# A change to a kernel

A Trainium2 kernel in raw Bass. Each change is traced through the code before it is run; then its result is given, and at the end why.

## The inputs

From the reference program:

~~~python
D_MODEL = 1024
BATCH = 1
SEQ = 256
DEPTH = 2
HEAD_DIM = 128
MOBA_HEADS = 4
RET_HEADS = 4
MOBA_BLOCK = 256
MOBA_TOPK = 3
MOBA_QCHUNK = 32
RET_CHUNK = 128
CONV_WIDTH = 3
PEER_HEADS = 8
PEER_NKEYS = 128
PEER_NEXPERTS = PEER_NKEYS * PEER_NKEYS
PEER_TOPK = 16
PEER_DKEY = 256
PEER_TOKCHUNK = 128
ROPE_THETA = 10000.0
EPS = 1e-6
N_EVEN = (DEPTH + 1) // 2
N_ODD = DEPTH // 2
MOBA_W = MOBA_HEADS * HEAD_DIM
RET_W = RET_HEADS * HEAD_DIM
EVEN_SPLITS = (MOBA_W, MOBA_W, MOBA_W, RET_W, RET_W, RET_W, RET_W)
EVEN_IN = sum(EVEN_SPLITS)
EVEN_OUT_IN = MOBA_W + RET_W
DEPTH_2 = 1
N_META = 16
BLOCK = 128
PAD_FRONT = BLOCK - N_META
HEAD_DIM_2 = 64
FOX_HEADS = 8
SWA_Q_HEADS = 8
SWA_KV_HEADS = 2
WINDOW = 128
N_BUCKETS = 32
MAX_DISTANCE = 128
D_FF = 2816
NEG = -1e30
FORGET_BIAS_INIT = 2.0
FOX_W = FOX_HEADS * HEAD_DIM_2
SWA_QW = SWA_Q_HEADS * HEAD_DIM_2
SWA_KVW = SWA_KV_HEADS * HEAD_DIM_2
D_IN = 3 * FOX_W + FOX_HEADS + SWA_QW + 2 * SWA_KVW + 2 * D_MODEL
def setup_inputs(seed=0):
    out = dict(first_inputs(seed))
    for name, value in second_inputs(seed + 1).items():
        if name != "x":
            out[name + "_2"] = value
    return out
def setup_inputs(seed=0):
    import zlib
    import numpy as np
    out = dict(_drawn_inputs(seed))
    spreads = {}
    factors = {'norm_ffn': 4.555,
     'forget_bias_2': 38.912,
     'fox_q_norm_2': 3.734,
     'fox_k_norm_2': 4.102,
     'swa_q_norm_2': 5.887,
     'swa_k_norm_2': 5.759,
     'swa_sinks_2': 8.0}
    for name, (base, spread) in spreads.items():
        noise = np.random.default_rng([zlib.crc32(name.encode()), seed]).standard_normal(out[name].shape)
        drawn = base * np.exp(spread * noise) if base else spread * noise
        out[name] = __import__('jax').numpy.asarray(drawn.astype(out[name].dtype))
    for name, factor in factors.items():
        out[name] = (out[name] * factor).astype(out[name].dtype)
    return out
~~~

## The kernel

This version passes the check below. Parts that the changes do not touch are left out, as marked.

~~~python
from contextlib import ExitStack
import numpy as np
import concourse.bass as bass
from concourse import mybir
ALU = mybir.AluOpType
ACT = mybir.ActivationFunctionType
AX = mybir.AxisListType
F32 = mybir.dt.float32
F32R = mybir.dt.float32r
F16 = mybir.dt.float16
U32 = mybir.dt.uint32
P = 128
D = 1024
K = D // P
S = 256
META = 16
TA = META + S
XS = slice(META, TA)
ALL = slice(0, TA)
NT = S // P
EPS = 1e-6
NEG = -1e30
HEADS = 4
RING = 4
AHEAD = 2
HELD = 40
HALF = 64
NKEYS = 128
# ... lines 29 to 32 left out
CHUNKS = NKEYS
FF = 2816
FC = FF // P
# ... lines 36 to 41 left out
EVEN_ITEMS = [("proj", 0)]
# ... lines 43 to 55 left out
MOBA_ITEMS = attention_items(HEADS * NT)
RET_ITEMS = [("inner", 0), ("inner", 1), ("outer", 0), ("inner", 2), ("outer", 1), ("gate", 0), ("inner", 3), ("outer", 2), ("gate", 1), ("outer", 3)]
RET_ITEMS += [("mean", j) for j in range(HEADS)] + [("gate", 2), ("gate", 3)]
ODD_ITEMS = [(kind, c) for c in range(K) for kind in ("cgate", "value", "bgate")]
FFN_ITEMS = [(kind, c) for c in range(FC) for kind in ("ffgate", "ffup")]
# ... lines 61 to 73 left out
BRANCH_ITEMS = [(kind, c) for c in range(K) for kind in ("foxout", "swaout")]
SEGMENTS = [("up", None, 0, 24), ("upcoef", None, 24, 16), ("pair", 0, 40, 40), ("pair", 40, 80, 8),
# ... lines 76 to 81 stand in the diff
    if _j == 5:
        QUERY_ITEMS.append(("rstd", 0))
# ... lines 84 to 87 left out
SLOTS_OF = {"up": 1, "upcoef": 1, "pair": 2, "down": 1}
STAGES = [("norm0", 1), ("even", len(EVEN_ITEMS)), ("ret", len(RET_ITEMS)), ("moba", len(MOBA_ITEMS)),
# ... lines 90 to 102 stand in the diff
W0 = {}
_n = 0
for _name, _count in STAGES:
    W0[_name] = _n
# ... lines 107 to 109 left out
    def linear(name, items, kinds, array, first=0):
        base[name] = len(slots)
        n = first
        for i, (kind, j) in enumerate(items):
# ... lines 114 to 131 left out
        for x, (kind, e, h, steps) in enumerate(SEGMENTS):
# ... lines 133 to 152 left out
SLOTS, SLOT0 = plan_slots()
# ... lines 154 to 169 left out
        self.sem, self.n = sem, 0
    def up(self):
        self.n += 1
        return 1
def build(nc, a):
    with ExitStack() as ctx:
        def sb(name, shape, dt=F32):
            return ctx.enter_context(nc.sbuf_tensor(name, shape, dt))
        def sem(name):
            return ctx.enter_context(nc.semaphore(name))
        stream = sb("stream", [P, K, TA])
        normed_parts = [sb(f"normed_{x}", [P, K * TA + P - META], F32R) for x in ("hi", "lo")]
        normed_hi, normed_lo = [x[:, 0:K * TA].rearrange("p (k t) -> p k t", k=K) for x in normed_parts]
        ring = sb("ring", [P, RING, D])
        ring_hi = sb("ring_hi", [P, RING, D], F32R)
# ... lines 185 to 190 stand in the diff
        sub_keys = desk[:, 0:16 * NKEYS].rearrange("p (h e) -> p h e", e=NKEYS)
        rows = desk[:, :].bitcast(F16).rearrange("p (b e t) -> p b e t", b=3, t=4)
        last = product[:, :, :].rearrange("p b t -> p (b t)").bitcast(F16).rearrange("p (e t) -> p e t", t=4)
        hot_second = [rows[:, b, 0:P, :] for b in range(3)] + [rstd[:, 0:2 * P].bitcast(F16).rearrange("p (e t) -> p e t", t=4)]
        hot_first = [rows[:, b, P:P + HALF, :] for b in range(3)] + [last[:, 0:HALF, :]]
        hot_gated = [x.rearrange("p (x e) t -> p x e t", x=2) for x in [rows[:, b, P + HALF:P + 3 * HALF, :] for b in range(3)] + [last[:, HALF:3 * HALF, :]]]
        with nc.sbuf_tensor("gate_b", [P, K, S], F32) as gate_b:
            pass
# ... lines 199 to 204 stand in the diff
        keys4 = sb("keys4", [P, NKEYS, 4], F16)
        small = sb("small", [P, 16])
        ranks = sb("ranks", [P, TOPK, 4], F16)
        with nc.sbuf_tensor("arena", [P, ARENA], F32) as arena:
            pass
        arena_parts = sb("arena_parts", [P, ARENA], F32R)
        acc = ctx.enter_context(nc.psum_tensor("acc", [P, 4, 512], F32))
        work = ctx.enter_context(nc.psum_tensor("work", [P, 4, 512], F32))
        def cst(name, rows=P):
            lo, hi = CONST[name]
            return const[0:rows, lo:hi]
# ... lines 216 to 222 stand in the diff
            at = used.get(group, 0)
            used[group] = at + n
            assert used[group] <= ARENA, group
            v = arena[:, at:at + n]
            names = "abcd"[:len(shape)]
            if len(shape) > 1:
                v = v.rearrange(f"p ({' '.join(names)}) -> p {' '.join(names)}",
                                **{x: s for x, s in zip(names[1:], shape[1:])})
            return v
# ... lines 232 to 246 left out
        cg = view("odd", [2, S])
        u_pad = view("odd", [2, S + 2])
        y_tmp = view("odd", [2, 2, S])
        used["peer"] = HELD * S
        query = view("peer", [16, S])
# ... lines 252 to 268 left out
        coef = arena[:, HELD * S:].rearrange("p (t e) -> p t e", e=HALF)
# ... lines 270 to 275 stand in the diff
        qk2ms = view("mix", [3, TA])
        bias2 = view("mix", [NT, FOXH, TA])
# ... lines 278 to 295 left out
        x_in, early_in, meta_in = sem("x_in"), sem("early_in"), sem("meta_in")
# ... lines 297 to 299 left out
        bank_free = [sem(f"bank_free{b}") for b in range(4)]
        chunk_ready, chunk_used = sem("chunk_ready"), sem("chunk_used")
        hi_ready, lo_ready = sem("hi_ready"), sem("lo_ready")
        squares_ready, plain_ready, lead_ready = sem("squares_ready"), sem("plain_ready"), sem("lead_ready")
        square_used, raw_lead, raw_ready = sem("square_used"), sem("raw_lead"), sem("raw_ready")
        coef_read, hots_used = sem("coef_read"), sem("hots_used")
        stream_block = sem("stream_block")
        normed_ready, stream_ready = sem("normed_ready"), sem("stream_ready")
# ... lines 308 to 315 left out
        ff_ready = sem("ff_ready")
        qksq_ready, qkstd_ready, qk2_ready = sem("qksq_ready"), sem("qkstd_ready"), sem("qk2_ready")
# ... lines 318 to 323 stand in the diff
        stored = sem("stored")
        vec = Tally(sem("vec_step"))
        own = Tally(sem("act_step"))
        def done(w):
            return bank_done[w % 4], w // 4 + 1
        def freed(w):
            return bank_free[w % 4], w // 4 + 1
        def plain(n, k, cols):
            return gate_b[:, k, :] if n in (1, 3) else normed[:, k, cols]
# ... lines 333 to 352 left out
        def product3(pe, out, n, k, hi, lo, start, stop, **more):
            m = n % RING
            w_hi, w_lo = ring_hi[:, m, k * P:(k + 1) * P], ring_lo[:, m, k * P:(k + 1) * P]
            pe.matmul(out, w_hi, hi, start=start, stop=False, **more)
            pe.matmul(out, w_hi, lo, start=False, stop=False, **more)
            return pe.matmul(out, w_lo, hi, start=False, stop=stop, **more)
# ... lines 359 to 366 left out
        def _(sp):
# ... lines 368 to 400 left out
            sp.dma_start(a["out"], stream[:, :, XS]).then_inc(stored, 16)
            sp.wait_ge(stored, 16)
        @block.gpsimd
# ... lines 404 to 412 stand in the diff
                    split_lo(pool, n)
            pool.wait_ge(stream_ready, 5)
            pool.memset(table[:, :], NEG).then_inc(memset_done, 1)
# ... lines 416 to 422 stand in the diff
                             (sinks[:, :], a["sinks"].partition_broadcast(P)),
                             (small[0:FOXH, 4:5], a["forget_bias"])]:
                pool.dma_start(dst, src).then_inc(const2_in, 16)
            pool.wait_ge(table_ready, 2)
            pool.dma_start(a["scratch"].rearrange("q h d -> h q d"),
                           table_out[0:FOXH, :].unsqueeze(1).to_broadcast([FOXH, P, DTAB])).then_inc(table_stored, 16)
# ... lines 429 to 435 left out
        def _(pe):
            def norm(n, cols):
                w = W0[f"norm{n}"]
                wait_bank(pe, w)
                width = cols.stop - cols.start
                if n in SUMMED:
                    pe.wait_ge(square_used, (K - 1) * (SUMMED.index(n) + 1))
# ... lines 443 to 449 stand in the diff
                width = cols.stop - cols.start
                wait_bank(pe, w)
                pe.wait_ge(lo_ready, n + 1)
# ... lines 453 to 465 stand in the diff
                            mm.then_inc(bank_done[(w + x) % 4], 1)
# ... lines 467 to 492 left out
            def even():
                w, n = W0["even"], SLOT0["even"]
# ... lines 495 to 501 stand in the diff
                    elif kind == "rot":
                        pe.wait_ge(*freed(W0["even"] + EVEN_ITEMS.index(("proj", j))))
                        wait_bank(pe, w)
                        pe.matmul(work[:, w % 4, 0:S], cst("rot"), qk1raw[:, j % 2, :], start=True, stop=True).then_inc(bank_done[w % 4], 1)
# ... lines 506 to 568 left out
            def peer(l):
                n = SLOT0[f"query{l}"]
                for i, (kind, j) in enumerate(QUERY_ITEMS):
                    w = W0[f"query{l}"] + i
                    if kind == "query":
                        if j == 0:
                            raw_queries(w, n, l)
                        elif j > 1:
                            project(w, n, slice(0, S), raw_hi, raw_lo)
# ... lines 578 to 584 stand in the diff
                    else:
# ... lines 586 to 593 left out
                def up(n, w, i=0, slots=4, step=1, coef_item=None):
                    pe.wait_ge(bank_free[w % 4], i * step + w // 4)
                    pe.wait_ge(lo_ready, i * slots + (n + 1))
                    for k in range(K):
                        mm = product3(pe, work[:, w % 4, 0:S], n, k, normed_hi[:, k, XS], normed_lo[:, k, XS], k == 0, k == K - 1)
                        if coef_item is not None and k == K // 2 - 1:
                            coefficients(*coef_item, i)
                    mm.then_inc(bank_done[w % 4], 1)
# ... lines 602 to 610 stand in the diff
                    for b in range(2):
                        pe.wait_ge(hots_ready, i * 16 + (2 * count + b + 1))
                        for t in range(4):
                            y = 4 * b + t
                            for x in range(2):
                                at = (2 * count + b) % 4
# ... lines 617 to 623 stand in the diff
                        for t in range(NT):
# ... lines 625 to 650 left out
                    if tail:
# ... lines 652 to 664 stand in the diff
            def mix():
                w0, n = W0["mix"], SLOT0["mix"]
                for i, (kind, j) in enumerate(MIX_ITEMS):
# ... lines 668 to 670 left out
                    if kind == "forget":
                        wait_bank(pe, w)
                        for k in range(K):
                            mm = pe.matmul(work[0:FOXH, w % 4, 0:TA], w_forget[:, k, :], normed[:, k, ALL], start=(k == 0), stop=(k == K - 1))
# ... lines 675 to 681 stand in the diff
                    elif kind == "mean":
                        wait_bank(pe, w)
                        pe.wait_ge(qksq_ready, j + 1)
                        pe.matmul(work[:, w % 4, 0:width], cst("inv_half"), qk2sq[:, j % 3, 0:width], start=True, stop=True).then_inc(bank_done[w % 4], 1)
# ... lines 686 to 726 left out
            def attend():
# ... lines 728 to 730 left out
                for i, (kind, u) in enumerate(ATT_ITEMS):
# ... lines 732 to 753 left out
                    else:
# ... lines 755 to 763 left out
                        for b in range(NT + 1):
                            rows, t = min(P, TA - b * P), max(b - 1, 0)
# ... lines 766 to 778 left out
            linear("evenout", lambda k: normed_hi[:, k, XS], lambda k: normed_lo[:, k, XS], S,
# ... lines 780 to 799 stand in the diff
            def split_to(n):
                while ahead[0] < len(SLOTS) and ahead[0] <= n + AHEAD:
                    split_hi(act, ahead[0])
                    ahead[0] += 1
            def norm(n, cols, written, beside=lambda k: None):
                w = W0[f"norm{n}"]
                width = cols.stop - cols.start
                for k in range(K):
                    if n in SUMMED:
                        break
                    act.wait_ge(*written(k))
                    act.activation(normed[:, k, cols], stream[:, k, cols], ACT.Square).then_inc(squares_ready, 1)
                if n == 0:
# ... lines 813 to 824 stand in the diff
            def split_and_square(name, n, cols, widths=1):
# ... lines 826 to 889 left out
            def peer(l):
# ... lines 891 to 893 left out
                def first_queries(k):
                    if k == 0:
                        split_to(n + 1)
                    elif k in (3, 4):
                        empty(w + k - 3, query[:, k - 3, :], work[:, (w + k - 3) % 4, 0:S])
# ... lines 899 to 904 stand in the diff
                    if kind == "query":
# ... lines 906 to 929 left out
                for x, (kind, e, h, steps) in enumerate(SEGMENTS):
# ... lines 931 to 960 left out
                    else:
# ... lines 962 to 967 stand in the diff
                    if kind == "cgate":
                        w = W0["odd"] + i
                        if c >= 2:
                            act.wait_ge(*freed(W0["odd"] + ODD_ITEMS.index(("value", c - 2))))
                        empty(w, cg[:, c % 2, :], work[:, w % 4, 0:S])
            def feed_forward(x, cols):
# ... lines 974 to 983 stand in the diff
                for i, (kind, j) in enumerate(MIX_ITEMS):
# ... lines 985 to 1036 left out
            def attend():
                w0 = W0["att"]
                def beside(u):
                    if u < UNITS:
                        split_to(SLOT0["gates"] + u // 2)
                    if u < 20 and u % 4 == 0 and u:
                        hold_gates(u // 4 - 1)
                def turn_copy(w, u, i):
                    h, t = u // NT, u % NT
                    if h >= 2:
                        act.wait_ge(*done(w0 + ATT_ITEMS.index(("mix", h - 2))))
                    act.wait_ge(*done(w))
                    act.activation(prob2[:, h % 2, 0:t + 1, t, :], work[:, w % 4, 0:(t + 1) * P].rearrange("p (b q) -> p b q", q=P), ACT.Copy)
                    act.activation(prob2[0:META, h % 2, t + 1, t, :], work[0:META, w % 4, (t + 1) * P:(t + 2) * P], ACT.Copy).then_inc(bank_free[w % 4], 1)
                softmax(ATT_ITEMS, w0, "att", scores2, HEADS * NT, lambda u: META + P * (u % NT + 1) + (0 if u < FOXH * NT else 1), turn_copy, beside)
# ... lines 1052 to 1072 stand in the diff
            mix()
            attend()
# ... lines 1075 to 1080 left out
        def _(dve):
            def step():
                dve.wait_ge(vec.sem, vec.n)
            ahead = [0]
            def split_to(n):
                while ahead[0] < len(SLOTS) and ahead[0] <= n + AHEAD:
                    if not any(ahead[0] in r for r in POOL_SLOTS):
                        split_lo(dve, ahead[0])
                    ahead[0] += 1
            def parts(k, cols, src, ready, hi=normed_hi, lo=normed_lo):
# ... lines 1091 to 1109 stand in the diff
            def even():
                n = SLOT0["even"]
# ... lines 1112 to 1196 left out
            def add_square(n, k, cols):
                width = cols.stop - cols.start
                if n in (1, 3):
                    x = K * (n // 2) + k + 1
                    dve.wait_ge(raw_lead, x)
                    dve.scalar_tensor_tensor(raw_lo[:, k, :], stream[:, k, XS], gains[:, n, k:k + 1], raw_hi[:, k, :].bitcast(F32), ALU.mult, ALU.subtract
# ... lines 1203 to 1209 stand in the diff
            def residual(name, n, cols, scale=1.0, slots=1, squares=None):
                width = cols.stop - cols.start
                for c in range(K):
                    w = W0[name] + c
                    split_to(SLOT0[name] + (c + 1) * slots - 1)
                    dve.wait_ge(*done(w))
# ... lines 1216 to 1242 left out
            def choose(l):
# ... lines 1244 to 1255 left out
                for t in range(NT):
# ... lines 1257 to 1308 left out
                    dve.tensor_reduce(psum8[:, t, 0, :], gate, AX.X, ALU.add).then_inc(vec.sem, vec.up())
                    step()
                    dve.reciprocal(psum8[:, t, 0, :], psum8[:, t, 0, :]).then_inc(vec.sem, vec.up())
                    step()
# ... lines 1313 to 1320 stand in the diff
                    dve.wait_ge(*freed(W0[f"turn{l}"] + t))
                dve.tensor_copy(picks[:, 2, :], gate_rest).then_inc(vec.sem, vec.up())
                step()
                dve.tensor_tensor(picks[:, 3, :], gate_rest, picks[:, 2, :], ALU.subtract).then_inc(vec.sem, vec.up())
                step()
                c0 = l * CHUNKS
                def one_hots(count, tok, h0, w, i, pace=3):
                    for b in range(2):
# ... lines 1329 to 1335 left out
                        first, second = hot_first[at], hot_second[at]
# ... lines 1337 to 1355 left out
                for x, (kind, e, h, steps) in enumerate(SEGMENTS):
# ... lines 1357 to 1390 left out
                    if kind == "upcoef":
# ... lines 1392 to 1403 stand in the diff
                for i, (kind, c) in enumerate(ODD_ITEMS):
                    w = W0["odd"] + i
                    split_to(SLOT0["odd"] + i)
# ... lines 1407 to 1412 stand in the diff
                        dve.tensor_tensor(u_pad[:, b, 2:S + 2], work[:, w % 4, 0:S], cg[:, b, :], ALU.mult).then_inc(bank_free[w % 4], 1)
                        step()
                        dve.wait_ge(*freed(w))
                        dve.tensor_scalar(y_tmp[:, b, 0, :], u_pad[:, b, 0:S], conv[:, 0, c:c + 1], None, ALU.mult).then_inc(vec.sem, vec.up())
                        step()
                        dve.scalar_tensor_tensor(y_tmp[:, b, 1, :], u_pad[:, b, 1:S + 1], conv[:, 1, c:c + 1], y_tmp[:, b, 0, :], ALU.mult, ALU.add).then_inc(vec.sem, vec.up())
# ... lines 1419 to 1424 stand in the diff
                        dve.wait_ge(*freed(w))
                        parts(c, slice(0, S), y_tmp[:, b, 1, :], zy_ready, z2_hi, z2_lo)
            def feed_forward(x, cols):
# ... lines 1428 to 1435 stand in the diff
                        dve.wait_ge(*freed(w))
                        parts(c, cols, ff_hid[:, c % 2, 0:width], ff_ready, ff_hi, ff_lo)
# ... lines 1438 to 1492 left out
            def branch():
                for c in range(K):
# ... lines 1495 to 1498 left out
                    for x in range(2):
                        dve.wait_ge(*done(w + x))
                        dve.tensor_tensor(mix_t[:, b, x, :], work[:, (w + x) % 4, 0:S], gate2[x][:, c, :], ALU.mult).then_inc(bank_free[(w + x) % 4], 1)
                    for x in range(2):
                        dve.wait_ge(*freed(w + x))
                    dve.tensor_tensor(mix_y[:, b, :], mix_t[:, b, 0, :], mix_t[:, b, 1, :], ALU.add).then_inc(vec.sem, vec.up())
# ... lines 1505 to 1510 stand in the diff
                dve.memset(x[:, K * TA:].bitcast(F32), 0.0)
            split_to(-1)
# ... lines 1513 to 1516 left out
            retention()
# ... lines 1518 to 1530 stand in the diff
            mix()
# ... lines 1532 to 1537 left out
def fixed_arrays():
# ... lines 1539 to 1541 left out
    half = P // 2
# ... lines 1543 to 1557 left out
    cols = np.arange(TA)
# ... lines 1559 to 1582 left out
    gains = [x["norm_mix"][0], x["norm_ffn"][0], x["norm_mix"][1], x["norm_ffn"][1], x["final_norm"],
             x["ffn1_norm_2"][0], x["mix_norm_2"][0], x["ffn2_norm_2"][0]]
# ... lines 1585 to 1630 left out
~~~

## The check

Each version is built for the chip and then run in the instruction-level simulator with its race detector on. The run must end, and the outputs must be finite and agree with the reference within bounds. A version can fail by a data race, a semaphore race, a deadlock, NaN or inf, wrong values, a read of memory that it has not written, or a refusal by the build. The simulator fills memory that was never written with NaN and refuses most reads of bytes that still belong to an earlier tile. The race detector takes semaphore waits and drains, with what follows from them, as order. Queue order serves between TensorE's matmuls and transposes, except in the row-tile case below; on another engine it does not order a compute instruction's write after an earlier compute instruction's read, whatever the distance. It also counts as data races, when nothing orders them, two engines on one PSUM bank and 32-partition quadrant, reads included; two matmuls from different row tiles of one tiling mode into one bank and quadrant; and two Pool instructions in which different Q7 cores both read or both write the same 16 partitions, the cores being counted from each operand's start partition. A wait on an engine's compute instruction covers its earlier compute instructions. Most reads of SBUF or PSUM bytes last written under another tensor's name are refused, padding included.

## Change 1, to the kernel above

~~~diff
--- before.py
+++ after.py
@@ -76,6 +76,7 @@
             ("down", 48, None, 16), ("upcoef", None, 88, 16), ("pair", 64, 104, 16), ("pair", 80, 120, 8),
             ("down", 88, None, 32), ("down", 120, None, 8)]
 SUMMED = [1, 3, 6, 7]
+NORMS = [0, 1, 3, 6, 7]
 QUERY_ITEMS = []
 for _j in range(16):
     QUERY_ITEMS.append(("query", _j))
@@ -90,13 +91,13 @@
           ("evenout", K)]
 for _l in range(2):
     if _l == 1:
-        STAGES += [("norm2", 1), ("odd", len(ODD_ITEMS)), ("oddout", K)]
+        STAGES += [("odd", len(ODD_ITEMS)), ("oddout", K)]
     STAGES += [(f"norm{2 * _l + 1}", 1), (f"query{_l}", len(QUERY_ITEMS))]
     for _x, (_kind, _e, _h, _steps) in enumerate(SEGMENTS):
         if _x == 1:
             STAGES += [(f"turn{_l}", 2)]
         STAGES += [(f"expert{_l}.{_x}", _steps * ITEMS_OF[_kind])]
-STAGES += [("norm4", 1), ("norm5", 1), ("ffn1", len(FFN_ITEMS)), ("ffn1out", K),
+STAGES += [("ffn1", len(FFN_ITEMS)), ("ffn1out", K),
            ("norm6", 1), ("mix", len(MIX_ITEMS)), ("att", len(ATT_ITEMS)),
            ("branch", len(BRANCH_ITEMS)), ("mixout", K),
            ("norm7", 1), ("ffn2", len(FFN_ITEMS)), ("ffn2out", K)]
@@ -185,6 +186,7 @@
         ring_lo = sb("ring_lo", [P, RING, D], F32R)
         const = sb("const", [P, N_CONST])
         rstd = sb("rstd", [P, TA])
+        lead_gain = sb("lead_gain", [P, 2, K])
         desk = sb("desk", [P, 3 * 2 * (P + 4 * HALF)])
         normed = desk[:, 0:K * TA].rearrange("p (k t) -> p k t", k=K)
         product = sb("product", [P, 2, S])
@@ -199,6 +201,8 @@
         weighed = sb("weighed", [P, 2, 4, S], F32R)
         square_sum = gate_b.rearrange("p k t -> p (k t)")[:, 0:TA]
         square = gate_b.rearrange("p k t -> p (k t)")[:, TA:3 * TA].rearrange("p (b t) -> p b t", b=2)
+        by_token = desk[:, 0:NT * D].rearrange("p (t d) -> p t d", t=NT)
+        spare = gate_b.rearrange("p k t -> p (k t)")[:, 3 * TA:3 * TA + S]
         gate2 = [desk[:, 0:K * S].rearrange("p (k t) -> p k t", k=K), gate_b]
         picks = sb("picks", [P, 4, S], F16)
         gate_rest = rstd[:, 0:S]
@@ -216,7 +220,8 @@
         ident, iota = cst("ident"), cst("iota")
         gains = cst("gains").rearrange("p (n k) -> p n k", k=K)
         conv = cst("conv").rearrange("p (w k) -> p w k", k=K)
-        eps_col, eps64_col = small[:, 0:1], small[:, 1:2]
+        eps_col, eps64_col, eps2_col = small[:, 0:1], small[:, 1:2], small[:, 5:6]
+        gain45, root4 = lead_gain[:, 0, :], lead_gain[:, 1, :]
         used = {}
         def view(group, shape, arena=arena):
             n = int(np.prod(shape))
@@ -270,6 +275,10 @@
         ff_hi, ff_lo = [view("ffn", [FC, TA], arena_parts) for _ in range(2)]
         ff_hid = view("ffn", [2, TA])
         ff_silu = view("ffn", [2, TA])
+        ff_gate = view("ffn", [2, TA])
+        used["lead"] = 16384
+        squares = view("lead", [K, TA])
+        squares4 = view("lead", [K, S])
         qk2 = view("mix", [QK2, TA])
         qk2raw = view("mix", [3, TA])
         qk2sq = view("mix", [3, TA])
@@ -318,6 +327,10 @@
         forget_in, forget_out, forget_ready = sem("forget_in"), sem("forget_out"), sem("forget_ready")
         table_ready, table_stored, bias_in = sem("table_ready"), sem("table_stored"), sem("bias_in")
         branch_ready = sem("branch_ready")
+        first_turned, second_turned, back_done = sem("first_turned"), sem("second_turned"), sem("back_done")
+        gains_ready, lead_hi, lead_lo, lead_square = sem("gains_ready"), sem("lead_hi"), sem("lead_lo"), sem("lead_square")
+        sum_ready, sum_done, root_ready, silu_ready = sem("sum_ready"), sem("sum_done"), sem("root_ready"), sem("silu_ready")
+        meta_scaled, square4_ready = sem("meta_scaled"), sem("square4_ready")
         gate_done, gate_free = sem("gate_done"), sem("gate_free")
         gate_ready, forget_hi, forget_lo = sem("gate_ready"), sem("forget_hi"), sem("forget_lo")
         memset_done = sem("memset_done")
@@ -404,9 +417,13 @@
         def _(pool):
             pool.memset(eps_col, EPS).then_inc(memset_done, 1)
             pool.memset(eps64_col, HD2 * EPS).then_inc(memset_done, 1)
+            pool.memset(eps2_col, EPS * EPS).then_inc(memset_done, 1)
             for x, slots in enumerate(POOL_SLOTS):
                 if x % 3 == 0:
-                    pool.wait_ge(normed_ready, K * (2 * (x // 3) + 1))
+                    if x == 0:
+                        pool.wait_ge(normed_ready, K)
+                    else:
+                        pool.wait_ge(lead_lo, K)
                     pool.dma_start(desk[:, 0:16 * NKEYS], a[f"subkey{x // 3}"]).then_inc(keys_in, 16)
                 pool.wait_ge(lo_ready, slots[0])
                 for n in slots:
@@ -416,7 +433,7 @@
             pool.memset(forget[:, :, :], 0.0).then_inc(memset_done, 1)
             for b in range(2):
                 pool.memset(prob2[:, b, 1, 0, :], 0.0).then_inc(memset_done, 1)
-            pool.wait_ge(memset_done, 6)
+            pool.wait_ge(memset_done, 7)
             for dst, src in [(mask2[:, :, :], a["foxmask"]), (w_forget[:, :, :], a["w_forget"]),
                              (neg_head[0:FOXH, :, :], a["neg_head"]),
                              (table[0:NB, :], a["table"]), (onehot[0:NB + 1, :], a["onehot"]),
@@ -443,7 +460,7 @@
                     pe.matmul(work[:, w % 4, 0:width], cst("inv_d"), square_sum[:, 0:width], start=True, stop=True).then_inc(bank_done[w % 4], 1)
                     return
                 for k in range(K):
-                    pe.wait_ge(squares_ready, K * n + k + 1)
+                    pe.wait_ge(squares_ready, K * NORMS.index(n) + k + 1)
                     mm = pe.matmul(work[:, w % 4, 0:width], cst("inv_d"), normed[:, k, cols], start=(k == 0), stop=(k == K - 1))
                 mm.then_inc(bank_done[w % 4], 1)
             def project(w, n, cols, hi=normed_hi, lo=normed_lo):
@@ -453,13 +470,13 @@
                 for k in range(K):
                     mm = product3(pe, work[:, w % 4, 0:width], n, k, hi[:, k, cols], lo[:, k, cols], k == 0, k == K - 1)
                 mm.then_inc(bank_done[w % 4], 1)
-            def project_two(w, n, cols, norm):
+            def project_two(w, n, cols, ready, count):
                 width = cols.stop - cols.start
                 wait_bank(pe, w)
                 wait_bank(pe, w + 1)
                 pe.wait_ge(lo_ready, n + 2)
                 for k in range(K):
-                    pe.wait_ge(normed_ready, K * norm + k + 1)
+                    pe.wait_ge(ready, count + k + 1)
                     for x in range(2):
                         mm = product3(pe, work[:, (w + x) % 4, 0:width], n + x, k, normed_hi[:, k, cols], normed_lo[:, k, cols], k == 0, k == K - 1)
                         if k == K - 1:
@@ -495,7 +512,7 @@
                 for kind, j in EVEN_ITEMS:
                     if kind == "proj":
                         if j == 0:
-                            project_two(w, n, XS, 0)
+                            project_two(w, n, XS, normed_ready, 0)
                         elif j > 1:
                             project(w, n, XS)
                         n += 1
@@ -578,7 +595,7 @@
                         n += 1
                     elif kind == "rstd":
                         wait_bank(pe, w)
-                        pe.wait_ge(plain_ready, K * (2 * l + 1) + 1)
+                        pe.wait_ge(plain_ready, K * (l + 1) + 1)
                         for t in range(NT):
                             mm = pe.transpose(work[:, w % 4, t * P:(t + 1) * P], rstd[:, t * P:(t + 1) * P], ident)
                         mm.then_inc(bank_done[w % 4], 1)
@@ -602,9 +619,13 @@
                 def down(n, e, i=0, slots=4):
                     pe.wait_ge(chunk_ready, i * 4 + (l * CHUNKS + e + 1))
                     pe.wait_ge(lo_ready, i * slots + (n + 1))
-                    for k in range(K):
-                        mm = product3(pe, acc[:, k // 2, (k % 2) * S:(k % 2 + 1) * S], n, k, weighed[:, 0, e % 4, :], weighed[:, 1, e % 4, :],
-                                      e == 0 and k % 2 == 0, e == CHUNKS - 1, skip_group_check=True)
+                    m = n % RING
+                    for t in range(NT):
+                        by_hi, by_lo = [weighed[:, x, e % 4, t * P:(t + 1) * P] for x in range(2)]
+                        for x, (tokens, rows) in enumerate(((by_hi, ring_hi), (by_hi, ring_lo), (by_lo, ring_hi))):
+                            for half in range(2):
+                                mm = pe.matmul(acc[:, 2 * half + t, :], tokens, rows[:, m, half * 512:(half + 1) * 512],
+                                               start=(e == 0 and x == 0), stop=(e == CHUNKS - 1 and x == 2), skip_group_check=True)
                     mm.then_inc(chunk_used, 1)
                 def coefficients(w, count, i=0, step=3):
                     pe.wait_ge(bank_free[w % 4], i * step + w // 4)
@@ -617,7 +638,7 @@
                                 mm = pe.matmul(work[:, w % 4, y * HALF:(y + 1) * HALF], hot_second[at][:, :, t], hot_gated[at][:, x, :, t], start=(x == 0), stop=(x == 1))
                         mm.then_inc(*((hots_read, 1) if b == 0 else (bank_done[w % 4], 1)))
                 built = l * 2 * S // 8
-                pe.wait_ge(normed_ready, K * (2 * l + 2))
+                pe.wait_ge(normed_ready, K * (l + 2))
                 for x, (kind, e, h, steps) in enumerate(SEGMENTS):
                     w0, base, per, step = W0[f"expert{l}.{x}"], SLOT0[f"expert{l}.{x}"], 4 * SLOTS_OF[kind], ITEMS_OF[kind]
                     def turn_picks():
@@ -652,13 +673,28 @@
                         four(steps - tail, 0)
                     if kind == "upcoef":
                         built += S // 8
+                for c in range(K):
+                    pe.wait_ge(first_turned, 2 * l + c // 4 + 1)
+                    pe.wait_ge(second_turned, 2 * l + c // 4 + 1)
+                    for t in range(NT):
+                        mm = pe.transpose(acc[:, c // 2, (c % 2) * S + t * P:(c % 2) * S + (t + 1) * P], by_token[:, t, c * P:(c + 1) * P], ident)
+                    mm.then_inc(back_done, 1)
+            def mean_square(bank, width, count):
+                pe.wait_ge(sum_ready, count)
+                pe.matmul(acc[:, bank, 0:width], cst("inv_d"), square_sum[:, 0:width], start=True, stop=True).then_inc(sum_done, 1)
             def odd():
-                project_two(W0["odd"], SLOT0["odd"], XS, 2)
+                project_two(W0["odd"], SLOT0["odd"], XS, lead_lo, 0)
                 for i in range(2, len(ODD_ITEMS)):
+                    if i == 3:
+                        mean_square(0, S, 1)
                     project(W0["odd"] + i, SLOT0["odd"] + i, XS)
-            def feed_forward(x, n_norm, cols):
-                project_two(W0[f"ffn{x}"], SLOT0[f"ffn{x}"], cols, n_norm - 1)
+            def feed_forward(x, cols):
+                project_two(W0[f"ffn{x}"], SLOT0[f"ffn{x}"], cols, *((lead_lo, K) if x == 1 else (normed_ready, 4 * K)))
                 for i in range(2, len(FFN_ITEMS)):
+                    if x == 1 and i == 3:
+                        mean_square(0, TA, 2)
+                    if x == 1 and i == 24:
+                        mean_square(1, S, 3)
                     project(W0[f"ffn{x}"] + i, SLOT0[f"ffn{x}"] + i, cols)
                 linear(f"ffn{x}out", lambda k: ff_hi[:, k, cols], lambda k: ff_lo[:, k, cols], cols.stop - cols.start,
                        lambda k: (ff_ready, FC * (x - 1) + k + 1), FC)
@@ -675,7 +711,7 @@
                         mm.then_inc(bank_done[w % 4], 1)
                     elif kind == "proj":
                         if j == 0:
-                            project_two(w, n, cols, 5)
+                            project_two(w, n, cols, normed_ready, 3 * K)
                         elif j > 1:
                             project(w, n, cols)
                         n += 1
@@ -780,20 +816,17 @@
                    lambda k: freed(W0["moba"] + MOBA_ITEMS.index(("mix", k))) if k < HEADS else (mixed_ready, k - HEADS + 1),
                    first=[0, 4, 1, 5, 2, 6, 3, 7])
             peer(0)
-            norm(2, XS)
             odd()
             linear("oddout", lambda k: z2_hi[:, k, :], lambda k: z2_lo[:, k, :], S, lambda k: (zy_ready, k + 1))
             peer(1)
-            norm(4, XS)
-            norm(5, ALL)
-            feed_forward(1, 5, ALL)
+            feed_forward(1, ALL)
             norm(6, ALL)
             mix()
             attend()
             branch()
             linear("mixout", lambda k: normed_hi[:, k, XS], lambda k: normed_lo[:, k, XS], S, lambda k: (branch_ready, k + 1))
             norm(7, XS)
-            feed_forward(2, 7, XS)
+            feed_forward(2, XS)
         @block.scalar
         def _(act):
             ahead = [0]
@@ -813,12 +846,14 @@
                     split_to(-1)
                 act.wait_ge(*done(w))
                 act.activation(rstd[:, 0:width], work[:, w % 4, 0:width], ACT.Sqrt, bias=eps_col).then_inc(bank_free[w % 4], 1)
-                if n != 4:
-                    for k in range(K):
-                        x = K * (n - (n > 4)) + k + 1
-                        act.wait_ge(plain_ready, x)
-                        act.activation(normed_hi[:, k, cols], plain(n, k, cols), ACT.Copy).then_inc(lead_ready, 1)
-                        beside(k)
+                if n == 0:
+                    act.wait_ge(gains_ready, 1)
+                    act.activation(root4, root4, ACT.Sqrt, bias=eps_col).then_inc(own.sem, own.up())
+                    act.wait_ge(own.sem, own.n)
+                for k in range(K):
+                    act.wait_ge(plain_ready, K * NORMS.index(n) + k + 1)
+                    act.activation(normed_hi[:, k, cols], plain(n, k, cols), ACT.Copy).then_inc(lead_ready, 1)
+                    beside(k)
             def split_all(name, widths=1):
                 for c in range(K):
                     split_to(SLOT0[name] + (c + 1) * widths - 1)
@@ -899,6 +934,9 @@
                     elif k == 6:
                         split_to(n + 2)
                 norm(2 * l + 1, XS, None, first_queries)
+                if l:
+                    act.wait_ge(meta_scaled, 1)
+                    act.activation(normed_hi[:, :, 0:META], product[:, 0, 0:K * META].rearrange("p (k t) -> p k t", k=K), ACT.Copy).then_inc(meta_scaled, 1)
                 n += 2
                 for i, (kind, j) in enumerate(QUERY_ITEMS):
                     w = W0[f"query{l}"] + i
@@ -962,6 +1000,27 @@
                         with act.Fori(0, steps // 4 - 1) as i:
                             four(4, i)
                 ahead[0] = SLOT0[f"expert{l}.{len(SEGMENTS) - 1}"] + SEGMENTS[-1][3] + AHEAD
+                act.wait_ge(chunk_used, (l + 1) * CHUNKS)
+                for half in range(2):
+                    act.activation(by_token[:, 0, half * 512:(half + 1) * 512], acc[:, 2 * half, :], ACT.Copy).then_inc(first_turned, 1)
+                lead_norm(l)
+            def lead_norm(l):
+                n, cols = (SLOT0["odd"], XS) if l == 0 else (SLOT0["ffn1"], ALL)
+                for k in range(K):
+                    gain = gains[:, 2, k:k + 1] if l == 0 else gain45[:, k:k + 1]
+                    act.wait_ge(stream_block, l * K + k + 1)
+                    act.activation(normed_hi[:, k, XS], stream[:, k, XS], ACT.Copy, scale=gain).then_inc(lead_hi, 1)
+                    act.activation(squares[:, k, XS], stream[:, k, XS], ACT.Square, scale=1.0 if l == 0 else root4[:, k:k + 1]).then_inc(lead_square, 1)
+                    if k == 4:
+                        split_to(n)
+                if l:
+                    act.activation(squares[:, :, 0:META], stream[:, :, 0:META], ACT.Square).then_inc(lead_square, 1)
+                split_to(n + 1)
+                act.wait_ge(sum_done, l + 1)
+                if l:
+                    act.activation(rstd[:, 0:META], acc[:, 0, 0:META], ACT.Sqrt, bias=eps_col)
+                act.activation(rstd[:, cols.stop - cols.start - S:cols.stop - cols.start], acc[:, 0, cols.stop - cols.start - S:cols.stop - cols.start], ACT.Sqrt,
+                               bias=eps_col if l == 0 else eps2_col).then_inc(root_ready, 1)
             def odd():
                 for i, (kind, c) in enumerate(ODD_ITEMS):
                     split_to(SLOT0["odd"] + i)
@@ -974,10 +1033,19 @@
                 width = cols.stop - cols.start
                 for i, (kind, c) in enumerate(FFN_ITEMS):
                     split_to(SLOT0[f"ffn{x}"] + i)
+                    if kind == "ffup" and x == 1 and c < K:
+                        act.activation(squares4[:, c, :], stream[:, c, XS], ACT.Square).then_inc(square4_ready, 1)
+                    if kind == "ffup" and x == 1 and c == 12:
+                        act.wait_ge(sum_done, 3)
+                        act.activation(spare, acc[:, 1, 0:S], ACT.Sqrt, bias=eps_col).then_inc(root_ready, 1)
                     if kind == "ffgate":
                         w = W0[f"ffn{x}"] + i
                         if c >= 2:
                             act.wait_ge(ff_ready, FC * (x - 1) + c - 1)
+                        if x == 1:
+                            act.wait_ge(*freed(w))
+                            act.activation(ff_silu[:, c % 2, :], ff_gate[:, c % 2, :], ACT.Silu).then_inc(silu_ready, 1)
+                            continue
                         empty(w, ff_silu[:, c % 2, 0:width], work[:, w % 4, 0:width], ACT.Silu)
             def mix():
                 w0, n = W0["mix"], SLOT0["mix"]
@@ -1052,21 +1120,16 @@
                 for b in range(4):
                     for x in range(2):
                         finish_gates(b, x)
-            act.wait_ge(memset_done, 2)
-            after = lambda name: lambda k: freed(W0[name] + k)
+            act.wait_ge(memset_done, 3)
             norm(0, XS, lambda k: (x_in, 16))
             even()
             retention()
             moba()
             split_and_square("evenout", 1, XS)
             peer(0)
-            norm(2, XS, lambda k: (stream_block, k + 1))
             odd()
             split_and_square("oddout", 3, XS)
             peer(1)
-            norm(4, XS, lambda k: (stream_block, K + k + 1))
-            act.wait_ge(meta_in, 16)
-            norm(5, ALL, lambda k: (stream_block, 2 * K + k + 1))
             feed_forward(1, ALL)
             split_and_square("ffn1out", 6, ALL, 3)
             norm(6, ALL, None)
@@ -1091,19 +1154,19 @@
                 dve.tensor_copy(hi[:, k, cols], src).then_inc(vec.sem, vec.up())
                 step()
                 dve.tensor_tensor(lo[:, k, cols], src, hi[:, k, cols].bitcast(F32), ALU.subtract).then_inc(ready, 1)
-            def norm(n, cols, dst=None, beside=lambda k: None):
+            def norm(n, cols, beside=lambda k: None):
                 w = W0[f"norm{n}"]
                 width = cols.stop - cols.start
                 dve.wait_ge(*freed(w))
                 dve.reciprocal(rstd[:, 0:width], rstd[:, 0:width]).then_inc(vec.sem, vec.up())
                 step()
-                first = K * (n - (n > 4))
+                first = K * NORMS.index(n)
                 for k in range(K + 1):
                     beside(k)
                     if k < K:
-                        dve.scalar_tensor_tensor(dst[:, k, cols] if dst is not None else plain(n, k, cols), stream[:, k, cols], gains[:, n, k:k + 1], rstd[:, 0:width], ALU.mult, ALU.mult
-                                                 ).then_inc(stream_block if n == 4 else plain_ready, 1)
-                    if k and n != 4:
+                        dve.scalar_tensor_tensor(plain(n, k, cols), stream[:, k, cols], gains[:, n, k:k + 1], rstd[:, 0:width], ALU.mult, ALU.mult
+                                                 ).then_inc(plain_ready, 1)
+                    if k:
                         dve.wait_ge(lead_ready, first + k)
                         dve.tensor_tensor(normed_lo[:, k - 1, cols], plain(n, k - 1, cols), normed_hi[:, k - 1, cols].bitcast(F32), ALU.subtract
                                           ).then_inc(normed_ready, 1)
@@ -1203,7 +1266,7 @@
                                              ).then_inc(raw_ready, 1)
                 if k:
                     s = (K - 1) * SUMMED.index(n) + k - 1
-                    dve.wait_ge(squares_ready, K * n + k + 1)
+                    dve.wait_ge(squares_ready, K * NORMS.index(n) + k + 1)
                     if k > 1:
                         dve.wait_ge(square_used, s)
                     dve.tensor_tensor(square_sum[:, 0:width], square_sum[:, 0:width], square[:, k % 2, 0:width], ALU.add).then_inc(square_used, 1)
@@ -1313,8 +1376,14 @@
                     dve.tensor_tensor(gate, gate, psum8[:, t, 0, :].unsqueeze(2).to_broadcast([P, PH, TOPK]), ALU.mult).then_inc(picks_ready, 1)
             def peer(l):
                 split_to(SLOT0[f"query{l}"])
-                norm(2 * l + 1, XS, None, lambda k: k == 3 and split_to(SLOT0[f"query{l}"] + 1))
+                norm(2 * l + 1, XS, lambda k: k == 3 and split_to(SLOT0[f"query{l}"] + 1))
                 split_to(SLOT0[f"query{l}"] + 2)
+                if l:
+                    dve.wait_ge(meta_in, 16)
+                    scaled = product[:, 0, 0:K * META].rearrange("p (k t) -> p k t", k=K)
+                    dve.tensor_tensor(scaled, stream[:, :, 0:META], gains[:, 5, :].unsqueeze(2).to_broadcast([P, K, META]), ALU.mult).then_inc(meta_scaled, 1)
+                    dve.wait_ge(meta_scaled, 2)
+                    dve.tensor_tensor(normed_lo[:, :, 0:META], scaled, normed_hi[:, :, 0:META].bitcast(F32), ALU.subtract).then_inc(vec.sem, vec.up())
                 choose(l)
                 split_lo(dve, SLOT0[f"expert{l}.1"])
                 for t in range(NT):
@@ -1392,12 +1461,33 @@
                         built += S // 8
                 ahead[0] = SLOT0[f"expert{l}.{len(SEGMENTS) - 1}"] + SEGMENTS[-1][3] + AHEAD
                 dve.wait_ge(chunk_used, c0 + CHUNKS)
-                for k in range(K):
-                    dve.tensor_tensor(stream[:, k, XS], stream[:, k, XS], acc[:, k // 2, (k % 2) * S:(k % 2 + 1) * S], ALU.add).then_inc(stream_block, 1)
+                for half in range(2):
+                    dve.tensor_copy(by_token[:, 1, half * 512:(half + 1) * 512], acc[:, 2 * half + 1, :]).then_inc(second_turned, 1)
+                lead_norm(l)
+            def lead_norm(l):
+                n, width = (SLOT0["odd"], S) if l == 0 else (SLOT0["ffn1"], TA)
+                for k in range(K + 1):
+                    if k < K:
+                        dve.wait_ge(back_done, l * K + k + 1)
+                        dve.tensor_tensor(stream[:, k, XS], stream[:, k, XS], acc[:, k // 2, (k % 2) * S:(k % 2 + 1) * S], ALU.add).then_inc(stream_block, 1)
+                    if k:
+                        gain = gains[:, 2, k - 1:k] if l == 0 else gain45[:, k - 1:k]
+                        dve.wait_ge(lead_hi, l * K + k)
+                        dve.scalar_tensor_tensor(normed_lo[:, k - 1, XS], stream[:, k - 1, XS], gain, normed_hi[:, k - 1, XS].bitcast(F32), ALU.mult, ALU.subtract
+                                                 ).then_inc(lead_lo, 1)
                 dve.wait_ge(stream_block, K * (l + 1))
                 dve.engine_nop().then_inc(stream_ready, 1)
+                split_to(n)
+                dve.wait_ge(lead_square, K + l * (K + 1))
+                dve.tensor_reduce(square_sum[:, 0:width], squares[:, :, TA - width:TA].rearrange("p k t -> p t k"), AX.X, ALU.add).then_inc(sum_ready, 1)
+                split_to(n + 1)
+                dve.wait_ge(root_ready, l + 1)
+                dve.reciprocal(rstd[:, 0:width], rstd[:, 0:width]).then_inc(vec.sem, vec.up())
+                step()
+                if l == 0:
+                    dve.tensor_tensor(spare, rstd[:, 0:S], rstd[:, 0:S], ALU.mult).then_inc(vec.sem, vec.up())
+                    step()
             def odd():
-                split_to(SLOT0["odd"])
                 for b in range(2):
                     ins = dve.memset(u_pad[:, b, 0:2], 0.0)
                 ins.then_inc(vec.sem, vec.up())
@@ -1407,6 +1497,8 @@
                     b = c % 2
                     if kind == "value":
                         dve.wait_ge(*freed(w - 1))
+                        dve.tensor_tensor(cg[:, b, :], cg[:, b, :], spare, ALU.mult).then_inc(vec.sem, vec.up())
+                        step()
                         dve.wait_ge(*done(w))
                         if c >= 2:
                             dve.wait_ge(zy_ready, c - 1)
@@ -1419,6 +1511,8 @@
                         step()
                         dve.scalar_tensor_tensor(y_tmp[:, b, 0, :], u_pad[:, b, 2:S + 2], conv[:, 2, c:c + 1], y_tmp[:, b, 1, :], ALU.mult, ALU.add).then_inc(vec.sem, vec.up())
                         step()
+                        dve.tensor_tensor(y_tmp[:, b, 0, :], y_tmp[:, b, 0, :], rstd[:, 0:S], ALU.mult).then_inc(vec.sem, vec.up())
+                        step()
                     elif kind == "bgate":
                         dve.wait_ge(*done(w))
                         dve.tensor_tensor(y_tmp[:, b, 1, :], work[:, w % 4, 0:S], y_tmp[:, b, 0, :], ALU.mult).then_inc(bank_free[w % 4], 1)
@@ -1428,8 +1522,29 @@
                 width = cols.stop - cols.start
                 for i, (kind, c) in enumerate(FFN_ITEMS):
                     split_to(SLOT0[f"ffn{x}"] + i)
-                    if kind == "ffup":
-                        w = W0[f"ffn{x}"] + i
+                    w = W0[f"ffn{x}"] + i
+                    if kind == "ffgate" and x == 1:
+                        dve.wait_ge(*done(w))
+                        dve.tensor_tensor(ff_gate[:, c % 2, :], work[:, w % 4, 0:width], rstd[:, 0:width], ALU.mult).then_inc(bank_free[w % 4], 1)
+                        if c == 9:
+                            dve.wait_ge(square4_ready, K)
+                            dve.tensor_reduce(square_sum[:, 0:S], squares4[:, :, :].rearrange("p k t -> p t k"), AX.X, ALU.add).then_inc(sum_ready, 1)
+                        elif c == 13:
+                            dve.wait_ge(root_ready, 3)
+                            dve.reciprocal(spare, spare).then_inc(vec.sem, vec.up())
+                            step()
+                        elif c > 13:
+                            k = c - 14
+                            dve.scalar_tensor_tensor(stream[:, k, XS], stream[:, k, XS], gains[:, 4, k:k + 1], spare, ALU.mult, ALU.mult).then_inc(vec.sem, vec.up())
+                    elif kind == "ffup" and x == 1:
+                        dve.wait_ge(*done(w))
+                        dve.tensor_tensor(ff_hid[:, c % 2, :], work[:, w % 4, 0:width], rstd[:, 0:width], ALU.mult).then_inc(bank_free[w % 4], 1)
+                        dve.wait_ge(*freed(w))
+                        dve.wait_ge(silu_ready, c + 1)
+                        dve.tensor_tensor(ff_hid[:, c % 2, :], ff_hid[:, c % 2, :], ff_silu[:, c % 2, :], ALU.mult).then_inc(vec.sem, vec.up())
+                        step()
+                        parts(c, cols, ff_hid[:, c % 2, :], ff_ready, ff_hi, ff_lo)
+                    elif kind == "ffup":
                         dve.wait_ge(*freed(w - 1))
                         dve.wait_ge(*done(w))
                         dve.tensor_tensor(ff_hid[:, c % 2, 0:width], work[:, w % 4, 0:width], ff_silu[:, c % 2, 0:width], ALU.mult).then_inc(bank_free[w % 4], 1)
@@ -1505,6 +1620,8 @@
                     step()
                     parts(c, XS, mix_y[:, b, :], branch_ready)
             dve.wait_ge(const_in, 16)
+            dve.tensor_tensor(root4, gains[:, 4, :], gains[:, 4, :], ALU.mult).then_inc(gains_ready, 1)
+            dve.tensor_tensor(gain45, gains[:, 4, :], gains[:, 5, :], ALU.mult).then_inc(vec.sem, vec.up())
             dve.tensor_copy(keys4[:, :, :], iota.unsqueeze(2).to_broadcast([P, NKEYS, 4]))
             dve.tensor_copy(ranks[:, :, :], iota[:, 0:TOPK].unsqueeze(2).to_broadcast([P, TOPK, 4]))
             for x in normed_parts:
@@ -1518,13 +1635,9 @@
             moba()
             residual("evenout", 1, XS, squares=1)
             peer(0)
-            norm(2, XS)
             odd()
             residual("oddout", 3, XS, squares=3)
             peer(1)
-            norm(4, XS, stream)
-            dve.wait_ge(meta_in, 16)
-            norm(5, ALL)
             feed_forward(1, ALL)
             residual("ffn1out", 5, ALL, 0.5, 3, squares=6)
             norm(6, ALL)
~~~

### Trace

1. The diff, in order.
   - `NORMS` lists the norms that keep their own stage. Stages norm2, norm4 and norm5 go.
   - New tensor `lead_gain` [P,2,K]; views `by_token` (desk 0:2048) and `spare` (gate_b 816:1072); `eps2_col`.
   - Arena views `ff_gate`, `squares` and `squares4`; about fifteen semaphores.
   - Pool: a third memset, the wait for 7, and `lead_lo` as the gate on the second key load.
   - PE: counts use `NORMS`; `project_two` takes a semaphore. `down` now has tokens stationary and writes acc bank `2 * half + t`. Back-transposes go into acc with `back_done`. `mean_square` writes acc banks 0 and 1.
   - ACT and DVE: `by_token` copies, `lead_norm`, meta scaling, late scaling by `rstd` in `odd` and ffn1, and the delayed final norm of `stream`.

2. Counts. `squares_ready` and `plain_ready` advance by K per entry of `NORMS`. Norm 1 has index 1, so `plain_ready` runs from 9 to 16, and the PE's `K * (l + 1) + 1` is 9 for l=0 and 17 for l=1, which is norm 3's first. `normed_ready, 3 * K` precedes norm 6 and `4 * K` precedes norm 7. These agree. Pool memsets before `wait_ge(memset_done, 7)`: three small, one table, one forget, two prob2, which makes 7.

3. Spaces. ffn uses 2·5984 + 3·544 = 13600 floats, below 16384, where `squares` starts. `squares` ends at 18560 and `squares4` at 20608. `coef` starts at 10240, and its 64 columns for 256 tokens would end at 26624. Does `squares` overwrite live `coef`? ACT waits `chunk_used, (l + 1) * CHUNKS` first, and chunks reach the PE only after their weights are built, so the earlier accesses are behind that wait.

4. Maths of the merged norms. `root4` becomes sqrt(g4² + EPS), so the mean of squares is mean(g4²x²) + EPS·mean(x²). Adding EPS² gives exactly the product of both norms' denominators. The meta columns use plain `Square` with `eps_col` and gain 5. DVE waits `meta_in`, and ACT reaches those columns after `meta_scaled` 1, so the bytes are present.

5. `down`. For t=0, half=0, x=0, the output `acc[:, 0, :]` is 512 columns, one whole bank. `start` at e=0, x=0 falls once per bank, because (half, t) maps to banks 0, 2 for t=0 and 1, 3 for t=1. No group clears another's bits. Bank 2·half+t holds tokens of t and channels of half, and the ACT copies (banks 0, 2) and DVE copies (banks 1, 3) place them in `by_token` accordingly. The layout is right.

6. `by_token` overwrites desk, where the one-hots were. ACT and DVE both wait for the last `chunk_used`. The PE's hot reads precede its last `down` in program order, and the Trainium skill's tensor-engine page states that matmuls start and complete in program order. The overwrite is ordered. The Pool load of subkey1 into desk waits `lead_lo` ≥ 8. DVE reaches that after `back_done` 8, hence after every transpose read of `by_token`.

7. Back-transposes against the copies out of acc. c=0 and c=1 write bank `c // 2` = 0 after `first_turned` ≥ 1 (ACT has read bank 0) and `second_turned` ≥ 1 (DVE has read bank 1). c=2 and 3 write bank 1. c=4..7 write banks 2 and 3 after both counts reach 2. The copies are safely out first.

8. Back-transposes against the adds in `lead_norm`. PE: `mm.then_inc(back_done, 1)` after each c. DVE: `dve.wait_ge(back_done, l * K + k + 1)`, then an add that reads `acc[:, k // 2, (k % 2) * S:(k % 2 + 1) * S]`. For l=0, k=0, DVE waits for 1 and reads bank 0, columns 0 to 255, on all four quadrants. Meanwhile the PE moves on to c=1, whose waits are `first_turned` ≥ 1 and `second_turned` ≥ 1, both already met by c=0. Its transposes write bank 0, columns 256 to 511, on the same partitions. Does anything hold c=1 until the add at k=0 ends? The PE loop contains only those two waits. `stream_block`, which the add increments, is not waited on by the PE there.
   Does anything hold the add until c=1 is written? Its wait is 1, not 2. The columns are disjoint, but the Trainium skill's PSUM page says that a collision is by bank and quadrant, a different address in the same bank included. The pair is therefore unordered.

9. The middle and last trips repeat it. At k=2, DVE waits for 3 and reads bank 1 while c=3 writes bank 1. At k=6 it waits for 7 and reads bank 3 while c=7 writes it. For odd k the wait covers both halves of the bank, and the next c goes to another bank, so only even k is exposed. In the removed code, the adds followed `chunk_used` of the final chunk, with no PE write to acc in flight.

10. Later places. `mean_square(0, S, 1)` writes bank 0 after `sum_ready`, incremented by DVE after all its adds. ACT reads it after `sum_done`. `spare` is written by DVE before `odd` reads it, with a step between. In ffn1, `mean_square(1, S, 3)` uses bank 1 after `sum_ready` 3. `ff_gate` slot c%2 is rewritten after DVE has waited on `silu_ready` for the earlier c. `meta_scaled` rises from DVE and then from ACT, each after the other's wait, so its value is unambiguous.

11. Weighing. No deadlock or wrong formula turned up in the printed lines. The unordered pair in step 8 is in `peer(0)`, structural on every schedule, and counted by the check as a PSUM bank conflict. The forecast is a data race, first between the PE transpose for c=1 and the DVE add for k=0 on acc bank 0.

Verdict before the run: it fails with a data race (chance of passing: 6 in 100).

### Result

The version failed with a data race.

~~~text
PsumBankConflict: PSUM bank conflict (core 0): DVE READ(acc) and the earlier PE WRITE(acc) both use PSUM bank 0, partitions 0-31, and nothing orders them: the earlier instruction is PE instruction #7005 and engine DVE is only synchronized with PE instructions through #7003.
Prior Instruction I-5716 :  PE Matmult out=[dt.float32@acc_set+384:[[2048, 128], [1, 128]]] in=[dt.float32@const_set:[[1126, 128], [1, 128]], dt.float32@desk_set+1152:[[2304, 128], [1, 128]]] start_tensor_calc=True stop_tensor_calc=True is_transpose=True tile_size=(128, 128) tile_position=(0, 0)  update:S[back_done]++1
Current Instruction I-21672 : DVE TensorTensor wait:S[back_done]>=1 out=[dt.float32@stream_set+16:[[2176, 128], [1, 256]]] in=[dt.float32@stream_set+16:[[2176, 128], [1, 256]], dt.float32@acc_set:[[2048, 128], [1, 256]]] op=AluOpType.add  update:S[stream_block]++1
~~~

## Trying a fix

Step 8 found this fault. PE instruction #7005, whose output begins at acc+384, is the second transpose of c=1; DVE is synchronized only through #7003, the last of c=0, because `back_done` ≥ 1 admits its k=0 add. A repair must hold each add until both channel blocks of its bank are written.

~~~diff
--- before.py
+++ after.py
@@ -1469,5 +1469,5 @@
                 for k in range(K + 1):
                     if k < K:
-                        dve.wait_ge(back_done, l * K + k + 1)
+                        dve.wait_ge(back_done, l * K + k // 2 * 2 + 2)
                         dve.tensor_tensor(stream[:, k, XS], stream[:, k, XS], acc[:, k // 2, (k % 2) * S:(k % 2 + 1) * S], ALU.add).then_inc(stream_block, 1)
                     if k:
~~~

The waits become 2, 2, 4, 4, 6, 6, 8, 8, plus 8 for the second layer. Each add then follows every transpose into its bank, while later transposes go to other banks. The PE waits on no add in that loop, so no cycle arises, and the last count is the 8 that the loop supplies. No space changes. The remaining risk is a second fault in the rewritten norms, split counts or late scaling, much of which touches left-out lines. Chance of passing: 77 in 100.

The patched version passed the check.

The run confirms that the new counts order every add after both blocks of its bank; it was not run on a chip. The patch cures the fault and adds no more order than the bank rule needs. An even k's add no longer overlaps the transposes of the next c, while overlap with later banks stays. The text before the patch says that a repair must hold each add until both blocks are written, which is too strict: a PE wait for `stream_block` ≥ `l * K + c` before each odd c would instead hold the second block until the add at k = c - 1 has read the first.

## Why change 1 failed

The deciding rule is in the Trainium skill's PSUM page and in the check: two engines on one bank and quadrant collide, even on disjoint columns. Before the change, the DVE waited for the last `chunk_used` before its first add, and the PE wrote nothing to acc while the adds ran.

A chip would be harmed when the accesses overlap: the page gives PSUM_COLLISION and mostly wrong data for the reader.

The trace in hindsight. The forecast was right, and steps 8 and 9 decided it.

Recounted and true: 7 Pool memsets, 13600 ffn floats, `squares` to 18560, `plain_ready` 17, acc banks `2 * half + t`. In step 1, "about fifteen semaphores" is loose: the printed diff adds thirteen. Step 10's "each after the other's wait" for `meta_scaled` is inexact: DVE's increment follows only its `meta_in` wait, ACT's follows its wait for that increment, and DVE then waits for 2, so the value is still unambiguous.

Step 3 closes `coef` on "chunks reach the PE only after their weights are built", which rests on left-out lines. The patched version changes only the `back_done` wait and passes, so in the simulator the doubts closed in steps 3 to 7 and 10 hold.

To carry over. When one engine fills a PSUM bank in two pieces and another engine reads each piece on its own semaphore count, check every write to that bank in the quadrants read, not just to the columns read: each must either be covered by the count or be held until the read is done.
